# A change to a kernel

A Trainium2 kernel in raw Bass. Each change is traced through the code before it is run; then its result is given, and at the end why.

## The inputs

From the reference program:

~~~python
D_MODEL = 1024
BATCH = 1
SEQ = 256
DEPTH = 4
N_MIXERS = 3
MEM_LEN = 256
BLOCK = 128
ROPE_THETA = 10000.0
NEG = -1e30
LN_EPS = 1e-5
RMS_EPS = 1e-6
A_HEADS = 16
A_KV_HEADS = 4
A_HEAD_DIM = 64
A_WINDOW = 128
LRU_WIDTH = D_MODEL
LRU_BLOCKS = 4
LRU_BLOCK_W = LRU_WIDTH // LRU_BLOCKS
LRU_CONV = 4
LRU_C = 8.0
C_HEADS = 8
C_NOPE = 128
C_ROPE = 64
C_V = 128
C_Q_RANK = 384
C_KV_RANK = 256
X_HEADS = 4
X_HEAD_DIM = D_MODEL // X_HEADS
D_FF = 2816
FFN_CONV = 3
ALPHA = (2.0 * DEPTH) ** 0.25
BETA = (8.0 * DEPTH) ** -0.25
N_A = (DEPTH + 2) // 3
N_B = (DEPTH + 1) // 3
N_C = DEPTH // 3
DEPTH_2 = 2
HEAD_DIM = 64
N_HEADS_TOTAL = D_MODEL // HEAD_DIM
N_MEM_HEADS = 4
N_MIX_HEADS = N_HEADS_TOTAL - N_MEM_HEADS
D_MIX = N_MIX_HEADS * HEAD_DIM
D_MEMQ = N_MEM_HEADS * HEAD_DIM
MEM_TOKENS = 256
CONV_WIDTH = 3
Q_BLOCK = 128
DILATED_BRANCHES = ((128, 1), (512, 4), (2048, 16))
N_MIXERS_2 = 2
N_A_LAYERS = (DEPTH_2 + 1) // 2
N_B_LAYERS = DEPTH_2 // 2
NORM_EPS = 1e-6
def setup_inputs(seed=0):
    out = dict(first_inputs(seed))
    for name, value in second_inputs(seed + 1).items():
        if name != "x":
            out[name + "_2"] = value
    return out
def setup_inputs(seed=0):
    import zlib
    import numpy as np
    out = dict(_drawn_inputs(seed))
    spreads = {}
    factors = {'a_sinks': 4.158,
     'b_conv_b': 6.776,
     'b_b_rgate': 8.0,
     'b_b_igate': 8.0,
     'c_q_norm': 8.0,
     'c_kv_norm': 8.0,
     'f_conv_b': 8.0,
     'norm_mem_2': 4.576,
     'conv_b_2': 2.719}
    for name, (base, spread) in spreads.items():
        noise = np.random.default_rng([zlib.crc32(name.encode()), seed]).standard_normal(out[name].shape)
        drawn = base * np.exp(spread * noise) if base else spread * noise
        out[name] = __import__('jax').numpy.asarray(drawn.astype(out[name].dtype))
    for name, factor in factors.items():
        out[name] = (out[name] * factor).astype(out[name].dtype)
    return out
~~~

## The kernel

This version passes the check below. Parts that the changes do not touch are left out, as marked.

~~~python
from contextlib import ExitStack
import concourse.bass as bass
from concourse import mybir
F32 = mybir.dt.float32
F32R = mybir.dt.float32r
ACT = mybir.ActivationFunctionType
ALU = mybir.AluOpType
AX = mybir.AxisListType.X
P = 128
SEQ = 256
TB = SEQ // P
D = 1024
KT = D // P
# ... lines 14 to 21 left out
A_HEADS, A_KV, HD = 16, 4, 64
C_HEADS, C_NOPE, C_ROPE, C_V, C_QR, C_KVR = 8, 128, 64, 128, 384, 256
X_HEADS, X_HD = 4, 256
LRU_TAPS, LRU_C = 4, 8.0
MIX_HEADS, MEM_HEADS = 12, 4
D_MIX, D_MEMQ = MIX_HEADS * HD, MEM_HEADS * HD
# ... lines 28 to 33 left out
SIGNALS = (
# ... lines 35 to 63 left out
LOADS = ("mem_in", "const_in", "par_in", "x_in", "rows_in", "mask_in", "small_in", "tri_in", "mem2_in", "stored")
def rows(ap, n=P):
    return ap.rearrange("(k p) n -> p k n", p=n)
class Signals:
    def __init__(self, nc, ctx):
        self.of = {n: ctx.enter_context(nc.semaphore(n)) for n in SIGNALS + LOADS}
        self.landed = [ctx.enter_context(nc.semaphore(f"w_landed{s}")) for s in range(RAW)]
    def __getitem__(self, name):
        return self.of[name]
class Memory:
    def __init__(self, nc, ctx, t):
        sbuf = lambda name, shape, dt=F32: ctx.enter_context(nc.sbuf_tensor(name, shape, dt))
        self.raw = sbuf("w_raw", [P, RAW, UNIT])
        self.hi = sbuf("w_hi", [P, RING, UNIT], F32R)
        self.lo = sbuf("w_lo", [P, RING, UNIT], F32R)
        self.psum = ctx.enter_context(nc.psum_tensor("psum", [P, 8, BANK], F32))
        self.x_tok = sbuf("x_tok", [P, TB, D])
        self.n_tok = sbuf("n_tok", [P, TB, D])
        self.xt = [sbuf(f"xt_{part}", [P, KT, SEQ], F32R) for part in ("hi", "lo")]
        self.hid = [sbuf(f"hid_{part}", [P, 2, SEQ], F32R) for part in ("hi", "lo")]
        self.gain_row = sbuf("gain_row", [P, D])
        self.bias_row = sbuf("bias_row", [P, D])
        self.third_row = sbuf("third_row", [P, D])
        self.ident = sbuf("ident", [P, P])
        self.rope_cos = sbuf("rope_cos", [P, TB, HD])
        self.rope_sin = sbuf("rope_sin", [P, TB, HD])
        self.mask = sbuf("mask", [P, P + SEQ])
        self.mem_kt = sbuf("mem_kt", [P, KT, SEQ])
        self.mem_v = sbuf("mem_v", [P, TB, D])
        self.qt = sbuf("qt", [P, KT, SEQ])
        self.kt = sbuf("kt", [P, KT, SEQ])
        self.v = sbuf("v", [P, TB, D])
        self.qrt = sbuf("qrt", [P, 4, SEQ])
        self.krt = sbuf("krt", [P, 2, SEQ])
        self.e = sbuf("e", [P, 2, 2, TB * SEQ])
        self.pt = sbuf("pt", [P, 2, 2, TB * SEQ])
        self.tok = sbuf("tok", [P, TB, D])
        self.swap = self.n_tok[:, 1, BANK:2 * BANK]
        self.stat = sbuf("stat", [P, 2, 4, 4])
        self.norm = sbuf("norm", [P, 32])
        self.neg_half = sbuf("neg_half", [P, 2])
        self.small = sbuf("small", [P, 8, 24])
        self.parameters(t, sbuf)
    def parameters(self, t, sbuf):
# ... lines 108 to 111 left out
        for name, w, b, depth in (("f", t["f_conv_w"], t["f_conv_b"], DEPTH),
                                  ("g", t["conv_w_2"], t["conv_b_2"], DEPTH_2)):
            for l in range(depth):
                taps = tile(w[l])
                batches.append(((name, l), [taps[0:half]]))
                batches.append((None, [taps[half:TAPS * 2 * FT], vec(b[l])]))
        batches.append(("lru", [tile(t["b_conv_w"][0]), tile(t["b_conv_b"]), tile(t["b_b_rgate"]),
                                tile(t["b_b_igate"]), tile(t["b_lambda"])]))
        stage = self.e[:].rearrange("p a b n -> p (a b n)")
        self.par = sbuf("par", [P, sum(a.shape[0] for _, parts in batches for a in parts)])
        self.par_loads, self.par_turns, at = [], [], 0
        for j, (name, parts) in enumerate(batches):
# ... lines 124 to 126 left out
            for a in parts:
                self.par_loads.append((stage[r:r + a.shape[0], j * P:(j + 1) * P], a))
                r += a.shape[0]
            self.par_turns.append((stage[0:r, j * P:(j + 1) * P], r, at))
# ... lines 131 to 134 left out
    def mixer_keys(self, i):
        return self.kt[:, i, :] if i < KT else self.mem_kt[:, i - KT + MEM_HEADS, :]
    def quad(self, k):
        return self.psum[:, k, :].rearrange("p (a n) -> p a n", a=4)
    def pair(self, k):
        return self.psum[:, k, :].rearrange("p (a n) -> p a n", a=2)
KEYS = {True: (slice(0, P), slice(P, P + SEQ)), False: (slice(0, SEQ), slice(SEQ, 2 * SEQ))}
# ... lines 142 to 144 left out
HALF = KT // 2
# ... lines 146 to 151 left out
class Attention:
    def __init__(self, heads, per, tiles, mask, scale, sink=False, decay=False):
        self.heads, self.per, self.tiles = heads, per, tiles
# ... lines 155 to 162 stand in the diff
        return 2 + (i if self.of.per == 2 else self.g % 2)
    def turn_bank(self, i):
        return 4 + (i if self.of.per == 2 else self.g % 2)
# ... lines 166 to 178 stand in the diff
CROSS = Attention(X_HEADS, 1, 2, False, X_HD ** -0.5)
FORGETTING = Attention(MIX_HEADS, 2, 1, True, 1.0, decay=True)
DILATED = Attention(MIX_HEADS, 2, 1, True, HD ** -0.5)
MEMORY = Attention(MEM_HEADS, 2, 1, False, HD ** -0.5)
# ... lines 183 to 191 left out
class Engine:
    def __init__(self, nc, m, s, t, counts):
        self.nc, self.m, self.s, self.t, self.counts = nc, m, s, t, counts
        self.made, self.passed = {}, {}
# ... lines 196 to 201 stand in the diff
        n = self.made[name] = self.made.get(name, 0) + 1
        self.counts[(name, *which)] = (name, n)
# ... lines 204 to 219 left out
    def nothing(self, *args):
        pass
    def fill_first(self, fill, c):
        fill(self, c)
    start = memory_keys_values = turn_params = first_features = second_memory = end = nothing
    norm_rows = norm_part = norm_scale = add_part = add_scale = norm_finish_last = norm_to_features = nothing
    next_gains = sums_to = second_memory_norm = second_memory_features = nothing
    sliding_start = query_half = rotate_query_half = turn_query_half = keep_query_half = recurrent_block = nothing
    latent_start = latent_keys = keep_latent_keys = latent_query = keep_latent_query = nothing
    cross_start = cross_queries = keep_cross_queries = cross_query = keep_cross_query = nothing
    forgetting_start = forgetting_tiles = nothing
    keep_forgetting_tiles = dilated_start = late_queries = turn_late_queries = keep_late_queries = nothing
    late_keys = turn_late_keys = keep_late_keys = memory_queries = keep_memory_queries = nothing
    scores = shift = exponentials = normalise = transposes = probabilities = values = output = nothing
    sum_unit = out_finish = feed_forward = fill_last = nothing
def attend(e, groups, fill, settle):
    n = len(groups)
    e.scores(groups[0])
    for c in range(n + 4):
        e.fill_first(fill, c)
        if c < n:
            e.shift(groups[c])
        if 1 <= c <= n:
            e.normalise(groups[c - 1])
        e.fill_last(fill, c)
        if c + 1 < n:
            e.scores(groups[c + 1])
        if 2 <= c <= n + 1:
            e.values(groups[c - 2])
        if 1 <= c <= n:
            e.transposes(groups[c - 1])
        if 3 <= c < n + 3:
            e.output(groups[c - 3])
        if c < n:
            e.exponentials(groups[c])
# ... lines 255 to 270 stand in the diff
        e.sum_unit(1, (0,))
    elif c == 6:
        e.sum_unit(1, (1,))
        e.sum_unit(2)
    elif c == 7:
        e.sum_unit(3)
def sliding(e, j):
    def fill(e, c):
        if c < 2:
            e.query_half(c)
        elif c == 2:
            e.rotate_query_half()
        elif c == 3:
            e.turn_query_half()
# ... lines 285 to 291 stand in the diff
            e.latent_keys(c + 2)
            e.latent_query(c + 2)
        wide_sums(e, c)
    def settle(e, c):
        if c < 2:
# ... lines 297 to 303 stand in the diff
            e.cross_query(3, 0)
            e.cross_query(3, 1)
        wide_sums(e, c)
    def settle(e, c):
# ... lines 308 to 310 left out
    e.cross_query(2, 0)
    e.cross_queries()
# ... lines 313 to 329 stand in the diff
            e.late_queries()
        elif c == 1:
# ... lines 332 to 348 stand in the diff
    e.memory_keys_values()
    e.turn_params()
    e.first_features()
    for l in range(DEPTH):
        last = l == DEPTH - 1
        e.stage(f"mix{l}")
        e.norm_rows(l, 0)
        if l % 3 == 0:
# ... lines 357 to 363 stand in the diff
        e.out_finish(e.norm_part, e.norm_scale, (f"mix{l}", "norm"))
        e.stage(f"cross{l}")
# ... lines 366 to 394 left out
class Sync(Engine):
# ... lines 396 to 412 left out
    def features(self, w, col0, tiles):
        for j in range(tiles):
            self.unit_in(rows(w)[:, :, col0 + j * P:col0 + (j + 1) * P])
    def tokens(self, w, col0, n, part=None):
        kn = 2 if n > 256 else 4 if n > P else KT
        first, last = part or (0, KT // kn)
        for j in range(first * kn, last * kn, kn):
# ... lines 420 to 474 left out
    def sum_unit(self, j, bs=(0, 1), c=0):
        if 0 in bs:
            self.unit_in(rows(self.w_out)[:, 2 * j:2 * j + 2, c * BANK:(c + 1) * BANK])
    def out_finish(self, part, scale, key):
        for j in range(KT // 2):
            self.sum_unit(j, c=1)
# ... lines 481 to 483 left out
    def forgetting_start(self):
        w = self.w = self.t["w_in_fox_2"][0]
        self.tokens(w, 3 * D_MIX, MIX_HEADS)
# ... lines 487 to 494 stand in the diff
            self.features(self.w, part * D_MIX + g * P, 1)
    def dilated_start(self):
        w = self.w = self.t["w_in_dil_2"][0]
        self.tokens(w, 0, BANK)
# ... lines 499 to 504 stand in the diff
    def late_keys(self):
        self.tokens(self.w, D_MIX + BANK, D_MIX - BANK)
    def memory_queries(self):
        self.features(self.w, 3 * D_MIX, D_MEMQ // P)
# ... lines 509 to 528 left out
class Tensor(Engine):
# ... lines 530 to 537 left out
    def take(self, k, n):
# ... lines 539 to 541 left out
        return [x[:, s, 0:k * n].rearrange("p (k n) -> p k n", k=k) for x in (self.m.hi, self.m.lo)]
# ... lines 543 to 546 left out
    def product(self, out, stat, mov, first, last):
        self.eng.matmul(out, stat[0], mov[0], start=first, stop=False)
# ... lines 549 to 556 left out
    def feature_out(self, out, unit, operand=None):
        hi, lo = unit
        n = hi.shape[1]
        for k in range(n):
            ins = self.product(out, (hi[:, k, :], lo[:, k, :]), (operand or self.operand)(k), k == 0, k == n - 1)
        return ins
    def project_features(self, what, tiles):
# ... lines 564 to 566 left out
        units = [self.take(KT, P) for _ in ks]
        for j in range(KT):
            for a, ((hi, lo), k) in enumerate(zip(units, ks)):
                ins = self.product(self.m.psum[:, k, 0:SEQ], (hi[:, j, :], lo[:, j, :]), self.operand(j),
# ... lines 571 to 575 left out
        for j in range(2, tiles, 2):
            k = 4 + (j // 2 + 1) % 4
            self.claim(k)
            for a in range(2):
                self.used(self.feature_out(self.m.pair(k)[:, a, :], self.take(KT, P)), "made", self.tag, what, j)
            self.free[k] = ("kept", self.tag, what, j)
    def project_tokens(self, what, ks, n, by="kept", part=None):
        kn = 2 if n > 256 else 4 if n > P else KT
        first, last = part or (0, KT // kn)
        if first == 0:
# ... lines 586 to 595 left out
    def token_products(self, k, n, b, u, unit):
        hi, lo = unit
# ... lines 598 to 604 left out
        units = []
# ... lines 606 to 621 left out
        src = self.m.x_tok if key[1] == "norm" or key[0] == "first" else self.m.n_tok if key[1] == "applied" else self.m.tok
# ... lines 623 to 673 left out
        for i, (src, r, _) in enumerate(self.m.par_turns):
# ... lines 675 to 681 left out
    def sliding_start(self, j):
# ... lines 683 to 691 left out
        def scored(g):
            self.wait_ge("kept", self.tag, "k_t", 2)
            self.wait_ge("kept", self.tag, f"q{g // 4}_t", g % 4 // 2 * 2)
# ... lines 695 to 698 left out
        def valued(g):
            self.wait_ge("kept", self.tag, "v", TB - 1)
# ... lines 701 to 708 left out
    def recurrent_block(self):
# ... lines 710 to 721 left out
        def sigmoids(blk):
            self.h = (self.tag, blk)
            for q in range(2):
                k = 6 + q
                self.claim(k)
                hi, lo = self.take(2, 2 * P)
# ... lines 728 to 741 left out
    def latent_start(self):
# ... lines 743 to 760 left out
        for g in range(2):
            k = 6 + g
            self.claim(k)
            hi, lo = self.take(3, 4 * C_ROPE)
# ... lines 765 to 773 left out
        def scored(g):
            self.wait_ge("kept", self.tag, "qr_t", g // 2 * 2)
            self.wait_ge("kept", self.tag, "q", g)
# ... lines 777 to 780 left out
        def valued(g):
            self.wait_ge("kept", self.tag, "v", g)
        self.ways = {LATENT: (scored, score, valued,
                              lambda h: [(h % 2, 0, C_V, lambda c: m.v[:, c, h * C_V:(h + 1) * C_V])])}
    def latent_keys(self, g):
# ... lines 786 to 790 left out
        hi, lo = self.take(2, 2 * kvw)
        for a in range(2):
            cs = slice(a * kvw, a * kvw + C_NOPE)
            ins = self.feature_out(m.pair(ks[0])[:, a, :], (hi[:, :, cs], lo[:, :, cs]), self.hidden)
        self.up(ins, "made", self.tag, "k", g)
        self.free[ks[0]] = ("kept", self.tag, "k", g)
        out = m.pair(ks[1])
        part = lambda a, q: a[:, q, :].rearrange("p (h d) -> p h d", h=2)[:, :, C_NOPE:kvw]
        for b in range(TB):
            for q in range(2):
                ins = self.product(out[:, b, :].rearrange("p (h d) -> p h d", h=2),
                                   self.hidden(q, slice(b * P, (b + 1) * P)),
                                   (part(hi, q), part(lo, q)), q == 0, q == 1)
        self.used(ins, "made", self.tag, "v", g)
        self.free[ks[1]] = ("kept", self.tag, "v", g)
    def latent_query(self, g):
        k = 4 + g
        self.claim(k)
        hi, lo = self.take(3, 2 * C_NOPE)
        for a in range(2):
            cs = slice(a * C_NOPE, (a + 1) * C_NOPE)
            ins = self.feature_out(self.m.pair(k)[:, a, :], (hi[:, :, cs], lo[:, :, cs]))
# ... lines 813 to 824 left out
    def cross_start(self, l):
        m = self.m
        per = X_HD // P
        def scored(g):
            self.wait_ge("kept", self.tag, "q", g)
# ... lines 830 to 834 left out
        def valued(g):
            self.wait_ge("kept", "start", "v1", TB - 1)
# ... lines 837 to 839 left out
        self.ways = {CROSS: (scored, score, valued, value)}
        self.project_blocks("first", (6, 7), BANK)
    def cross_queries(self):
        m = self.m
        for j in range(2):
            k = (4, 6)[j]
            self.claim(k)
            for b in range(TB):
                self.wait_ge("kept", self.tag, "first", b)
                for a in range(2):
                    c = (2 * j + a) * P
                    ins = self.eng.transpose(m.pair(k)[:, a, b * P:(b + 1) * P], m.n_tok[:, b, c:c + P], m.ident[:])
            self.up(ins, "made", self.tag, "q", j)
            self.free[k] = ("kept", self.tag, "q", j)
    def cross_query(self, j, a):
# ... lines 855 to 857 left out
        self.used(self.feature_out(self.m.pair(k)[:, a, :], self.take(KT, P)), "made", self.tag, "q", j)
        self.free[k] = ("kept", self.tag, "q", j)
# ... lines 860 to 866 stand in the diff
            for b in range(TB):
                ins = score(h - group.first, b, self.m.psum[:, k, KEYS[mask][b]])
            self.up(ins, "scored", self.tag, h)
            self.free[k] = ("masked", self.tag, h) if mask else ("exps", self.tag, group.g)
    def transposes(self, group):
        m, mask = self.m, group.of.mask
        for i, h in enumerate(group.heads):
# ... lines 874 to 876 left out
            for c, (cols, q0) in enumerate(TURNED[mask]):
                for b in range(q0 // P, TB):
                    first = KEYS[mask][b].start + c * P
                    ins = self.eng.transpose(m.psum[:, k, cols.start + b * P - q0:cols.start + (b + 1) * P - q0],
                                             m.e[:, group.g % 2, i, first:first + P], m.ident[:])
            self.up(ins, "probs_turned", self.tag, h)
            self.free[k] = ("probs", self.tag, h)
    def values(self, group):
# ... lines 885 to 891 stand in the diff
                for c, (cols, q0) in enumerate(TURNED[group.of.mask]):
                    ins = self.eng.matmul(m.psum[p0:p0 + wide, k, slot * SEQ + q0:(slot + 1) * SEQ], vals(c),
                                          m.pt[:, group.g % 2, i, cols], start=c == 0, stop=c == TB - 1)
        self.up(ins, "valued", self.tag, group.g)
        self.free[k] = ("ready", (self.tag, "out"), group.tile0)
    def memory_way(self):
        m = self.m
        def scored(g):
            self.wait_ge("kept", self.tag, "k", D_MEMQ // P - 2)
            self.wait_ge("kept", self.tag, "qm", 0)
# ... lines 902 to 904 left out
        def valued(g):
            self.wait_ge("kept", self.tag, "mv", TB - 1)
        return scored, score, valued, lambda h: [(0, (h % 2) * HD, HD, lambda c: m.mem_v[:, c, h * HD:(h + 1) * HD])]
# ... lines 908 to 910 left out
    def sum_unit(self, j, bs=(0, 1)):
        if 0 in bs:
# ... lines 913 to 923 stand in the diff
    def out_finish(self, part, scale, key):
        for b in range(TB):
            self.claim(b + 2)
        units = []
        def products(b, j):
            hi, lo = units[j]
            for k in (2 * j, 2 * j + 1):
                ins = self.product(self.m.psum[:, b + 2, :], self.out_tile(k, slice(b * P, (b + 1) * P)),
                                   (hi[:, k % 2, :], lo[:, k % 2, :]), k == 0, k == KT - 1)
            return ins
        for j in range(KT // 2):
            units.append(self.take(2, BANK))
# ... lines 936 to 955 left out
    def feed_forward(self, params, silu_half, memory):
        m = self.m
        def up_half(q, half):
# ... lines 959 to 961 left out
            self.used(self.feature_out(m.pair(k)[:, half, :], self.take(KT, P)), "made", self.tag, q)
            self.free[k] = ("conv", self.tag, q)
        def turned_tile(q):
            k = TILE_BANKS[q % 4]
            self.claim(k)
            for half in range(2):
                for b in range(TB):
                    self.wait_ge("kept", self.tag, "first", b)
                    c = (2 * half + q) * P
                    ins = self.eng.transpose(m.pair(k)[:, half, b * P:(b + 1) * P], m.n_tok[:, b, c:c + P],
# ... lines 972 to 974 left out
        def down_part(q, unit, b, c, first, last):
            cs, tb = slice(c * BANK, (c + 1) * BANK), slice(b * P, (b + 1) * P)
            stat = [x[:, q % 2, tb] for x in m.hid]
            for x, y in ((0, 0), (0, 1), (1, 0)):
                ins = self.eng.matmul(m.psum[:, b + 2 * c, :], stat[x], unit[y][:, 0, cs],
                                      start=first and x == y == 0, stop=last and x == 1)
            return ins
        self.project_blocks("first", (6, 7), BANK)
# ... lines 983 to 998 left out
        units = [self.take(1, D) for _ in range(2)]
# ... lines 1000 to 1014 left out
    def forgetting_start(self):
        m = self.m
        H = MIX_HEADS
        self.project_tokens("f", (4, 5), H, "masked")
# ... lines 1019 to 1026 stand in the diff
        self.wait_ge("pool", "ones")
        self.wait_ge("vec", self.tag, "log_f")
        self.claim(6)
        out = m.psum[:, 6, 0:2 * H]
        self.eng.matmul(out[:, 0:H], tri, lf[:, 0:H], start=True, stop=True)
# ... lines 1032 to 1038 stand in the diff
            self.wait_ge("kept", self.tag, "qk", g)
        def score(h, b, out):
# ... lines 1041 to 1044 left out
        self.ways = {FORGETTING: (scored, score, self.valued_2, self.value_2), MEMORY: self.memory_way()}
    def feature_pair(self, what, k, j):
        self.claim(k)
        for a in range(2):
# ... lines 1049 to 1055 stand in the diff
        return [(0, (h % 2) * HD, HD, lambda c: self.m.v[:, c, h * HD:(h + 1) * HD])]
    def tok_half(self, h):
        return lambda b, i: self.m.tok[:, b, h * BANK + i * P:h * BANK + (i + 1) * P]
    def dilated_start(self):
        m = self.m
        self.project_tokens("q0", (4, 5), BANK, "rotated")
        self.project_tokens("k0", (6, 7), BANK, "rotated")
        self.turn_tokens("q0", self.tok_half(0), 4, (0, 1))
# ... lines 1064 to 1069 stand in the diff
            return self.eng.matmul(out, m.qt[:, h // 2, b * P:(b + 1) * P], m.mixer_keys(h)[:, 0:out.shape[1]],
                                   start=True, stop=True)
        self.ways = {DILATED: (scored, score, self.valued_2, self.value_2), MEMORY: self.memory_way()}
    def late_queries(self):
        self.project_tokens("q1", (0, 1), D_MIX - BANK, "rotated")
    def turn_late_queries(self):
        self.turn_tokens("q1", self.tok_half(0), 2, (0,))
    def late_keys(self):
        self.project_tokens("k1", (6, 7), D_MIX - BANK, "rotated")
    def turn_late_keys(self):
        self.turn_tokens("k1", self.tok_half(1), 2, (1,))
    def memory_queries(self):
        self.feature_pair("qm", 0, 0)
class Splitter(Engine):
    total = 0
    split_next = 0
    def units(self, n=1):
        for _ in range(n):
            self.unit += 1
            last = min(self.unit - 1 + AHEAD, self.total - 1)
            if self.limit is not None:
                last = min(last, self.limit)
            while self.split_next <= last:
                self.split(self.split_next)
                self.split_next += 1
    def units_of(self, n):
        self.units(KT // (2 if n > 256 else 4 if n > P else KT))
class Scalar(Splitter):
    def split(self, u):
# ... lines 1099 to 1103 left out
        self.up(self.eng.copy(self.m.hi[:, s, :], self.m.raw[:, u % RAW, :]), "w_hi", u)
    def keep(self, copies, *which, scale=None):
        for dst, src in copies:
# ... lines 1107 to 1116 left out
    def project_features(self, what, tiles, dst, scale=None):
# ... lines 1118 to 1122 left out
        for j in range(2, tiles, 2):
            self.units(2)
            self.wait_ge("made", self.tag, what, j)
            self.keep(self.copies(dst, m.pair(4 + (j // 2 + 1) % 4), j, 2), what, j, scale=scale)
# ... lines 1127 to 1131 left out
    def split_banks(self, after, dst, tiles):
        for j in range(0, tiles, 2):
            nt = min(2, tiles - j)
            self.wait_ge("turned", self.tag, after, j)
            self.up(self.eng.copy(dst[0][:, j:j + nt, :], self.m.pair(4 + j // 2)[:, 0:nt, :]),
                    "x_hi", self.tag, after, j)
    def split_half(self, key, b, h):
        self.wait_ge("turned", key, b, h)
        self.up(self.eng.copy(self.m.xt[0][:, h * HALF:(h + 1) * HALF, b * P:(b + 1) * P],
# ... lines 1141 to 1146 left out
    def keep_first(self):
        for b in range(TB):
            self.units(2)
            self.wait_ge("made", self.tag, "first", b)
            self.keep([(self.m.n_tok[:, b, 0:BANK], self.m.psum[:, 6 + b, :])], "first", b)
    def turn_tokens(self, what, dst, tiles, ks, scale=None):
# ... lines 1153 to 1166 left out
        for i, (_, r, at) in enumerate(self.m.par_turns):
# ... lines 1168 to 1309 left out
    def output(self, group):
        self.wait_ge("valued", self.tag, group.g)
        src = self.m.pair(group.value_bank())[:, 0:group.of.tiles, :]
        self.up(self.eng.copy(self.m.xt[0][:, group.ts, :], src), "x_hi", self.tag, "out", group.tile0)
    def exponentials(self, group):
        m, a, s = self.m, group.of, group.g % 2
        keys = KEYS[a.mask]
# ... lines 1317 to 1338 left out
    def sum_unit(self, j, bs=(0, 1)):
        if 0 in bs:
            self.units()
# ... lines 1342 to 1370 left out
    def feed_forward(self, params, silu_half, memory):
        m = self.m
        col = lambda o: m.par[:, m.col[params] + o:m.col[params] + o + 1]
        def tile(q):
            s = q % 2
            out = [m.pair(TILE_BANKS[q % 4])[:, half, :] for half in range(2)]
# ... lines 1377 to 1417 left out
    def forgetting_start(self):
        m = self.m
        ab = m.small[:, 1, :]
        self.units_of(MIX_HEADS)
        self.wait_ge("vec", self.tag, "f_abs")
        self.up(self.eng.activation(ab, ab, ACT.Exp, scale=-1.0), "act", self.tag, "f_exp")
        self.project_tokens("v0", (6, 7), BANK, lambda b: m.v[:, b, 0:BANK])
        self.project_tokens("v1", (2, 3), D_MIX - BANK, lambda b: m.v[:, b, BANK:D_MIX])
# ... lines 1426 to 1440 stand in the diff
                   for h in range(2)], "qk", g)
    def dilated_start(self):
# ... lines 1443 to 1445 left out
        self.wait_ge("vec", self.tag, "zeroed")
        self.turn_tokens("q0", m.qt[:, 0:4, :], 4, (0, 1), DILATED.scale)
# ... lines 1448 to 1453 stand in the diff
    def keep_late_queries(self):
        self.turn_tokens("q1", self.m.qt[:, 4:6, :], 2, (0,), DILATED.scale)
    def keep_late_keys(self):
        self.turn_tokens("k1", lambda i: self.m.mixer_keys(8 + i), 2, (1,))
    def memory_queries(self):
        self.units(2)
    def keep_memory_queries(self):
        self.wait_ge("made", self.tag, "qm", 0)
        self.keep([(self.m.qrt[:, 0:2, :], self.m.pair(0))], "qm", 0)
class Vector(Splitter):
    fill_first = Engine.nothing
    def fill_last(self, fill, c):
        fill(self, c)
    def split(self, u):
        s = u % RING
        self.wait_ge("w_hi", u)
        self.up(self.eng.tensor_tensor(self.m.lo[:, s, :], self.m.raw[:, u % RAW, :],
                                       self.m.hi[:, s, :].bitcast(F32), ALU.subtract), "w_lo", u)
# ... lines 1472 to 1477 left out
    def low(self, dst, src, hi, tag, what, j, nt):
        self.wait_ge("x_hi", tag, what, j)
        n = self.up(self.eng.tensor_tensor(dst, src, hi.bitcast(F32), ALU.subtract), "ready", (tag, what), j)
# ... lines 1481 to 1485 left out
    def split_banks(self, after, dst, tiles):
        hi, lo = dst
        for j in range(0, tiles, 2):
            nt = min(2, tiles - j)
            self.low(lo[:, j:j + nt, :], self.m.pair(4 + j // 2)[:, 0:nt, :], hi[:, j:j + nt, :],
                     self.tag, after, j, nt)
        self.call("ready", self.made["ready"], "ready", (self.tag, after), "hid")
    def split_half(self, key, b, h):
        hi, lo = (x[:, h * HALF:(h + 1) * HALF, b * P:(b + 1) * P] for x in self.m.xt)
        self.wait_ge("x_hi", key, b, h)
        n = self.up(self.eng.tensor_tensor(lo, self.m.quad(turn_bank(key, b, h)), hi.bitcast(F32), ALU.subtract),
                    "ready", key, "bank", b, h)
        for j in range(h * HALF, (h + 1) * HALF):
# ... lines 1499 to 1512 left out
    def first_features(self):
        self.split_turned(("first", None))
    def zero_padding(self, tiles, *which):
        for half in range(2):
            ins = self.eng.memset(tiles[(1 - half) * HD:(2 - half) * HD, half:tiles.shape[1]:2, :], 0.0)
# ... lines 1518 to 1520 left out
        src = src.rearrange("p (h d) -> p h d", d=HD)
# ... lines 1522 to 1537 left out
    def sliding_start(self, j):
# ... lines 1539 to 1549 left out
        for b in range(TB):
            keys = m.tok[:, b, 0:2 * kw].rearrange("p (h c d) -> p h c d", c=2, d=HD)
# ... lines 1552 to 1562 left out
    def recurrent_block(self):
# ... lines 1564 to 1598 left out
        def gated(j):
            pair = slice(2 * j, 2 * j + 2)
# ... lines 1601 to 1625 left out
        for j in range(KT // 2):
            if j >= 2:
                gated(j)
            pair = slice(2 * j, 2 * j + 2)
            self.wait_ge("prod", self.tag, "gated", j)
            self.low(m.xt[1][:, pair, :], u[:, pair, :], m.xt[0][:, pair, :], self.tag, "out", 2 * j, 2)
# ... lines 1632 to 1647 left out
    def latent_start(self):
# ... lines 1649 to 1666 left out
        for g in range(2):
            self.units()
            self.wait_ge("made", self.tag, "qr", g)
            for b in range(TB):
                dst = m.tok[:, b, g * SEQ:(g + 1) * SEQ].rearrange("p (h d) -> p h d", h=4)
                self.up(self.rope(m.pair(6 + g)[:, b, :], 4, b, dst), "rotated", self.tag, "qr", g)
# ... lines 1673 to 1682 left out
    def output(self, group):
        hi, lo = self.m.xt
        self.low(lo[:, group.ts, :], self.m.pair(group.value_bank())[:, 0:group.of.tiles, :], hi[:, group.ts, :],
                 self.tag, "out", group.tile0, group.of.tiles)
    def shift(self, group):
        m, a, s = self.m, group.of, group.g % 2
        keys = KEYS[a.mask]
# ... lines 1690 to 1692 left out
        csum = m.norm[:, 8:8 + 2 * MIX_HEADS]
# ... lines 1694 to 1697 left out
        for i, h in enumerate(group.heads):
            src, e = m.psum[:, group.score_bank(i), :], m.e[:, s, i, :]
            self.wait_ge("scored", self.tag, h)
# ... lines 1701 to 1707 stand in the diff
                for b in range(TB):
                    ins = self.eng.tensor_reduce(mx[:, TB * i + b:TB * i + b + 1], e[:, keys[b]], AX, ALU.max)
            elif a.mask:
                for b in range(TB):
                    ins = self.eng.tensor_tensor_reduce(
                        e[:, keys[b]], src[:, keys[b]], m.mask[:, keys[b]], 1.0, LEAST, ALU.add, ALU.max,
# ... lines 1714 to 1729 left out
    def normalise(self, group):
        m, a, s = self.m, group.of, group.g % 2
# ... lines 1732 to 1742 left out
    def sum_unit(self, j, bs=(0, 1)):
        if 0 in bs:
            self.units()
# ... lines 1746 to 1830 left out
    def feed_forward(self, params, silu_half, memory):
        m = self.m
        col = lambda o: m.par[:, m.col[params] + o:m.col[params] + o + 1]
        def tile(q):
            s = q % 2
            out = [m.pair(TILE_BANKS[q % 4])[:, half, :] for half in range(2)]
            self.wait_ge("base", self.tag, q)
            first = []
            for d in range(1, TAPS):
                for half in (silu_half, 1 - silu_half):
                    cv = m.qt[:, 2 * s + half, :]
                    if d > 1:
                        self.after(first.pop(0))
# ... lines 1844 to 1846 left out
                    if d < TAPS - 1:
                        first.append(self.step(ins))
# ... lines 1849 to 1878 left out
    def forgetting_start(self):
        m = self.m
        H = MIX_HEADS
# ... lines 1882 to 1893 left out
        self.wait_ge("act", self.tag, "f_exp")
        self.after(self.log1p(ab, s, w8))
# ... lines 1896 to 1902 stand in the diff
        self.after(self.step(self.eng.tensor_copy(csum, m.psum[:, 6, 0:2 * H]), self.tag, "sums"))
# ... lines 1904 to 1910 stand in the diff
        self.zero_padding(self.m.kt, self.tag, "zeroed")
        self.units_of(BANK)
        self.rotated_tokens("q0", (4, 5), BANK, 0)
        self.units_of(BANK)
# ... lines 1915 to 1920 stand in the diff
        self.rotated_tokens("q1", (0, 1), D_MIX - BANK, 0)
    def late_keys(self):
        self.units_of(D_MIX - BANK)
        self.wait_ge("turned", self.tag, "k0", 2)
        self.rotated_tokens("k1", (6, 7), D_MIX - BANK, 1)
    def memory_queries(self):
        self.units(2)
class Pool(Engine):
# ... lines 1929 to 1935 left out
        self.before, self.mask_read = ("x_in",), None
        self.up(self.eng.memset(m.neg_half[:], -0.5), "pool", "neg_half")
        self.wait_ge("pool", "neg_half")
        for dst, src in ((m.ident[:], t["c_ident"]), (m.rope_cos[:], rows(t["c_cos"])),
                         (m.rope_sin[:], rows(t["c_sin"]))):
            self.load(dst, src, "const_in")
        self.wait_ge("mem_in")
        for dst, src in m.par_loads:
# ... lines 1944 to 1954 left out
    def load_mask(self, name, heads):
        m, src = self.m, self.t[name]
        if self.mask_read is not None:
            self.wait_ge(*self.mask_read)
        self.mask_read = ("masked", self.tag, heads - 1)
        self.load(m.mask[:, 0:P], src[0:P, 0:P], "mask_in", self.tag)
        self.load(m.mask[:, P:P + SEQ], src[P:SEQ, :], "mask_in", self.tag)
# ... lines 1962 to 1982 left out
    def sliding_start(self, j):
        m = self.m
        self.load_mask("c_mask_window", A_HEADS)
# ... lines 1986 to 1996 left out
    def latent_start(self):
        m = self.m
        self.load_mask("c_mask_causal", C_HEADS)
# ... lines 2000 to 2006 left out
    def next_gains(self):
# ... lines 2008 to 2013 left out
        elif self.tag == "gated0":
# ... lines 2015 to 2019 left out
    def second_memory_norm(self, l):
# ... lines 2021 to 2029 left out
            self.row(m.third_row[:], t["norm_mix_2"][0], "ffn3", "x")
        else:
# ... lines 2032 to 2045 stand in the diff
    for e in engines:
        program(e)
# ... lines 2048 to 2063 left out
def shape_constants():
# ... lines 2065 to 2073 left out
    return {
# ... lines 2075 to 2079 left out
        "c_mask_causal": np.where(d >= 0, f(0), neg).astype(f),
        "c_mask_dilated": np.where(count > 0, np.log(np.maximum(count, 1)), neg).astype(f),
# ... lines 2082 to 2098 left out
~~~

## The check

Each version is built for the chip and then run in the instruction-level simulator with its race detector on. The run must end, and the outputs must be finite and agree with the reference within bounds. A version can fail by a data race, a semaphore race, a deadlock, NaN or inf, wrong values, a read of memory that it has not written, or a refusal by the build. The simulator fills memory that was never written with NaN and refuses most reads of bytes that still belong to an earlier tile. The race detector takes semaphore waits and drains, with what follows from them, as order. Queue order serves between TensorE's matmuls and transposes, except in the row-tile case below; on another engine it does not order a compute instruction's write after an earlier compute instruction's read, whatever the distance. It also counts as data races, when nothing orders them, two engines on one PSUM bank and 32-partition quadrant, reads included; two matmuls from different row tiles of one tiling mode into one bank and quadrant; and two Pool instructions in which different Q7 cores both read or both write the same 16 partitions, the cores being counted from each operand's start partition. A wait on an engine's compute instruction covers its earlier compute instructions. Most reads of SBUF or PSUM bytes last written under another tensor's name are refused, padding included.

## Change 1, to the kernel above

~~~diff
--- before.py
+++ after.py
@@ -155,8 +155,8 @@
         self.mask, self.scale, self.sink, self.decay = mask, scale, sink, decay
         self.groups = heads // per
 class Group:
-    def __init__(self, g, of, first, head, tile0):
-        self.g, self.of, self.first, self.tile0 = g, of, first, tile0
+    def __init__(self, g, local, of, first, head, tile0):
+        self.g, self.local, self.of, self.first, self.tile0 = g, local, of, first, tile0
         self.heads = range(head, head + of.per)
         self.ts = slice(tile0, tile0 + of.tiles)
     def score_bank(self, i):
@@ -166,13 +166,12 @@
     def value_bank(self):
         return 6 + self.g % 2
 def groups_of(*attentions):
-    out, head, tile = [], 0, 0
-    for a in attentions:
+    out, head = [], 0
+    for a, tile0 in attentions:
         first = head
-        for _ in range(a.groups):
-            out.append(Group(len(out), a, first, head, tile))
+        for j in range(a.groups):
+            out.append(Group(len(out), j, a, first, head, tile0 + j * a.tiles))
             head += a.per
-            tile += a.tiles
     return out
 SLIDING = Attention(A_HEADS, 2, 1, True, HD ** -0.5, sink=True)
 LATENT = Attention(C_HEADS, 2, 2, True, (C_NOPE + C_ROPE) ** -0.5)
@@ -196,6 +195,7 @@
         self.dry = isinstance(nc, Nothing)
         self.unit = 0
         self.limit = None
+        self.order = range(HALF)
         self.tag = self.x = self.h = "start"
     def up(self, ins, name, *which):
         ins.then_inc(self.s[name], 1)
@@ -255,16 +255,20 @@
         settle(e, c)
         if 1 <= c <= n:
             e.probabilities(groups[c - 1])
-def narrow_sums(e, c):
+def narrow_sums(e, c, units=(0, 1, 2, 3)):
+    if c == 0:
+        e.order = units
     if c in (5, 7):
-        e.sum_unit((c - 5) // 2)
+        e.sum_unit(units[(c - 5) // 2])
     elif c == 9:
-        e.sum_unit(2, (0,))
+        e.sum_unit(units[2], (0,))
     elif c == 10:
-        e.sum_unit(2, (1,))
+        e.sum_unit(units[2], (1,))
     elif c == 11:
-        e.sum_unit(3)
+        e.sum_unit(units[3])
 def wide_sums(e, c):
+    if c == 0:
+        e.order = range(HALF)
     if c == 4:
         e.sum_unit(0)
     elif c == 5:
@@ -285,7 +289,7 @@
             e.keep_query_half()
         narrow_sums(e, c)
     e.sliding_start(j)
-    attend(e, groups_of(SLIDING), fill, Engine.nothing)
+    attend(e, groups_of((SLIDING, 0)), fill, Engine.nothing)
 def latent(e):
     def fill(e, c):
         if c < 2:
@@ -297,7 +301,7 @@
             e.keep_latent_keys(c + 2)
             e.keep_latent_query(c + 2)
     e.latent_start()
-    attend(e, groups_of(LATENT), fill, settle)
+    attend(e, groups_of((LATENT, 0)), fill, settle)
 def cross(e, l):
     def fill(e, c):
         if c == 0:
@@ -313,17 +317,19 @@
     e.cross_query(2, 1)
     e.keep_cross_queries()
     e.keep_cross_query(2)
-    attend(e, groups_of(CROSS), fill, settle)
+    attend(e, groups_of((CROSS, 0)), fill, settle)
 def forgetting(e):
     def fill(e, c):
         if c < 3:
-            e.forgetting_tiles(c + 3)
-        narrow_sums(e, c)
+            e.forgetting_tiles(2 * c)
+            e.forgetting_tiles(2 * c + 1)
+        narrow_sums(e, c, (3, 0, 1, 2))
     def settle(e, c):
         if c < 3:
-            e.keep_forgetting_tiles(c + 3)
+            e.keep_forgetting_tiles(2 * c)
+            e.keep_forgetting_tiles(2 * c + 1)
     e.forgetting_start()
-    attend(e, groups_of(FORGETTING, MEMORY), fill, settle)
+    attend(e, groups_of((MEMORY, D_MIX // P), (FORGETTING, 0)), fill, settle)
 def dilated(e):
     def fill(e, c):
         if c == 0:
@@ -332,17 +338,15 @@
             e.late_keys()
             e.turn_late_queries()
         elif c == 2:
-            e.memory_queries()
             e.turn_late_keys()
-        narrow_sums(e, c)
+        narrow_sums(e, c, (3, 0, 1, 2))
     def settle(e, c):
         if c == 1:
             e.keep_late_queries()
         elif c == 2:
             e.keep_late_keys()
-            e.keep_memory_queries()
     e.dilated_start()
-    attend(e, groups_of(DILATED, MEMORY), fill, settle)
+    attend(e, groups_of((MEMORY, D_MIX // P), (DILATED, 0)), fill, settle)
 def program(e):
     e.stage("start")
     e.start()
@@ -357,7 +361,8 @@
             sliding(e, l // 3)
         elif l % 3 == 1:
             e.recurrent_block()
-            for j in range(KT // 2):
+            e.order = range(HALF)
+            for j in e.order:
                 e.sum_unit(j)
         else:
             latent(e)
@@ -487,8 +492,6 @@
         for c, n in ((0, BANK), (BANK, D_MIX - BANK)):
             self.tokens(w, 2 * D_MIX + c, n)
         self.features(w, 3 * D_MIX + MIX_HEADS, D_MEMQ // P)
-        for g in range(3):
-            self.forgetting_tiles(g)
         self.w_out = self.t["w_out_2"][0]
     def forgetting_tiles(self, g):
         for part in range(2):
@@ -499,6 +502,7 @@
         self.tokens(w, D_MIX, BANK)
         for c, n in ((0, BANK), (BANK, D_MIX - BANK)):
             self.tokens(w, 2 * D_MIX + c, n)
+        self.memory_queries()
         self.w_out = self.t["w_out_2"][1]
     def late_queries(self):
         self.tokens(self.w, BANK, D_MIX - BANK)
@@ -860,7 +864,7 @@
     def scores(self, group):
         scored, score, _, _ = self.ways[group.of]
         mask = group.of.mask
-        scored(group.g)
+        scored(group.local)
         for i, h in enumerate(group.heads):
             k = group.score_bank(i)
             self.claim(k)
@@ -885,7 +889,7 @@
         m, k = self.m, group.value_bank()
         _, _, valued, value = self.ways[group.of]
         self.claim(k)
-        valued(group.g)
+        valued(group.local)
         for i, h in enumerate(group.heads):
             self.wait_ge("probs", self.tag, h)
             for slot, p0, wide, vals in value(h - group.first):
@@ -913,11 +917,12 @@
             self.out_unit = self.take(2, BANK)
         hi, lo = self.out_unit
         for b in bs:
-            if j == 0:
+            if j == self.order[0]:
                 self.claim(b)
             for k in (2 * j, 2 * j + 1):
                 ins = self.product(self.m.psum[:, b, :], self.out_tile(k, slice(b * P, (b + 1) * P)),
-                                   (hi[:, k % 2, :], lo[:, k % 2, :]), k == 0, k == KT - 1)
+                                   (hi[:, k % 2, :], lo[:, k % 2, :]), k == 2 * self.order[0],
+                                   k == 2 * self.order[-1] + 1)
         if 1 in bs:
             self.used(ins, "summed", self.tag, 1, 0)
             self.call("w_used", self.made["w_used"], "summed", self.tag, 0, 0)
@@ -1019,8 +1024,6 @@
         self.project_tokens("v0", (6, 7), BANK)
         self.project_tokens("v1", (2, 3), D_MIX - BANK)
         self.feature_pair("qm", 0, 0)
-        for g in range(2):
-            self.forgetting_tiles(g)
         tri, ones = m.swap[:, 0:P], m.swap[:, P:2 * P]
         lf = m.small[:, 6, :]
         self.wait_ge("tri_in")
@@ -1032,7 +1035,6 @@
         self.eng.matmul(out[:, H:2 * H], tri, lf[:, H:2 * H], start=True, stop=False)
         self.up(self.eng.matmul(out[:, H:2 * H], ones, lf[:, 0:H], start=False, stop=True), "made", self.tag, "sums")
         self.free[6] = ("vec", self.tag, "sums")
-        self.forgetting_tiles(2)
         self.turn_tokens("c", lambda b, i: m.tok[:, b, 0:P], 1, (7,))
         def scored(g):
             self.wait_ge("kept", self.tag, "c_t", 0)
@@ -1049,7 +1051,7 @@
             self.used(self.feature_out(self.m.pair(k)[:, a, :], self.take(KT, P)), "made", self.tag, what, j)
         self.free[k] = ("kept", self.tag, what, j)
     def forgetting_tiles(self, g):
-        self.feature_pair("qk", (1, 4, 5, 0, 1, 0)[g], g)
+        self.feature_pair("qk", 1 - g % 2, g)
     def valued_2(self, g):
         self.wait_ge("kept", self.tag, "v0" if g < 4 else "v1", TB - 1)
     def value_2(self, h):
@@ -1064,6 +1066,7 @@
         self.project_tokens("v0", (4, 5), BANK)
         self.turn_tokens("k0", self.tok_half(1), 4, (2, 3))
         self.project_tokens("v1", (6, 7), D_MIX - BANK)
+        self.memory_queries()
         def scored(g):
             self.wait_ge("kept", self.tag, f"k{g // 4}_t", g % 4 // 2 * 2)
         def score(h, b, out):
@@ -1426,15 +1429,12 @@
         self.memory_queries()
         self.keep_memory_queries()
         self.wait_ge("vec", self.tag, "zeroed")
-        for g in range(3):
-            self.forgetting_tiles(g)
-            self.keep_forgetting_tiles(g)
         self.turn_tokens("c", m.krt, 1, (7,))
     def forgetting_tiles(self, g):
         self.units(2)
     def keep_forgetting_tiles(self, g):
         m = self.m
-        src = m.pair((1, 4, 5, 0, 1, 0)[g])
+        src = m.pair(1 - g % 2)
         self.wait_ge("made", self.tag, "qk", g)
         self.eng.activation(m.qt[:, g, :], src[:, 0, :], ACT.Copy, scale=HD ** -0.5)
         self.keep([(m.mixer_keys(2 * g + h)[h * HD:(h + 1) * HD, :], src[h * HD:(h + 1) * HD, 1, :])
@@ -1448,6 +1448,8 @@
         self.project_tokens("v0", (4, 5), BANK, lambda b: m.v[:, b, 0:BANK])
         self.turn_tokens("k0", m.mixer_keys, 4, (2, 3))
         self.project_tokens("v1", (6, 7), D_MIX - BANK, lambda b: m.v[:, b, BANK:D_MIX])
+        self.memory_queries()
+        self.keep_memory_queries()
     def late_queries(self):
         self.units_of(D_MIX - BANK)
     late_keys = late_queries
@@ -1701,7 +1703,7 @@
             if a.decay:
                 for b in range(TB):
                     ins = self.eng.scalar_tensor_tensor(
-                        e[:, keys[b]], src[:, keys[b]], csum[:, b * MIX_HEADS + h:b * MIX_HEADS + h + 1],
+                        e[:, keys[b]], src[:, keys[b]], csum[:, b * MIX_HEADS + h - group.first:b * MIX_HEADS + h - group.first + 1],
                         m.mask[:, keys[b]], ALU.add, ALU.add)
                 self.up(ins, "masked", self.tag, h)
                 self.wait_ge("masked", self.tag, h)
@@ -1896,7 +1898,7 @@
         self.step(self.eng.tensor_tensor(lf, neg, s, ALU.subtract), self.tag, "log_f")
         self.units(3)
         self.units_of(D_MIX - BANK)
-        self.units(2 + 4)
+        self.units(2)
         csum, neg_c = m.norm[:, 8:8 + 2 * H], m.tok[:, :, 0:P]
         self.step(self.eng.memset(neg_c, 0.0))
         self.wait_ge("made", self.tag, "sums")
@@ -1904,7 +1906,6 @@
         for b in range(TB):
             self.up(self.eng.tensor_scalar(neg_c[:, b, 0:H], csum[:, b * H:(b + 1) * H], -1.0, None, ALU.mult),
                     "rotated", self.tag, "c")
-        self.units(2)
     def forgetting_tiles(self, g):
         self.units(2)
     def dilated_start(self):
@@ -1915,6 +1916,7 @@
         self.rotated_tokens("k0", (6, 7), BANK, 1)
         self.units_of(BANK)
         self.units_of(D_MIX - BANK)
+        self.units(2)
     def late_queries(self):
         self.units_of(D_MIX - BANK)
         self.wait_ge("turned", self.tag, "q0", 2)
@@ -2032,14 +2034,14 @@
             self.row(m.bias_row[:], t["norm_final_2"], "gated1", "x")
     def forgetting_start(self):
         m, t = self.m, self.t
-        self.load_mask("c_mask_causal", MIX_HEADS)
+        self.load_mask("c_mask_causal", MEM_HEADS + MIX_HEADS)
         self.tok_turned = ("turned", self.tag, "c", 0)
         self.wait_ge("turned", (f"ffn{DEPTH - 1}", "applied"), 1, 1)
         self.load(m.swap[:, 0:P], t["c_triangle"], "tri_in")
         self.load(m.small[:, 4, 0:MIX_HEADS], t["b_forget_2"][0].partition_broadcast(P), "small_in", self.tag)
         self.up(self.eng.memset(m.swap[:, P:2 * P], 1.0), "pool", "ones")
     def dilated_start(self):
-        self.load_mask("c_mask_dilated", MIX_HEADS)
+        self.load_mask("c_mask_dilated", MEM_HEADS + MIX_HEADS)
 def write(nc, m, s, t, counts, total):
     Splitter.total = total
     engines = [kind(nc, m, s, t, counts) for kind in (Sync, Tensor, Scalar, Vector, Pool)]
~~~

### Trace

1. The diff, hunk by hunk.
- `Group` gains `local`. `groups_of` takes (attention, tile0) pairs and gives `tile0 + j * a.tiles`.
- `Engine.order` starts as `range(HALF)`. `narrow_sums` takes `units` and sets `e.order` at c == 0. `wide_sums` and the recurrent path reset it.
- Forgetting: MEMORY runs first; tile pairs 2c and 2c+1 move into fill/settle 0 to 2, on PSUM banks `1 - g % 2`; unit order is (3, 0, 1, 2).
- Dilated: MEMORY runs first; the qm projection (bank 0, qrt) moves from fill 2 to the start.
- Sync, Tensor, Scalar and Vector unit counts follow.
- `scored`/`valued` receive `group.local`; the csum column becomes `h - group.first`.
- `sum_unit` start, stop and claim follow `order`.
- Pool: `load_mask` gets 16 heads.

2. Group numbers. `D_MIX // P` = 6. MEMORY: g 0, 1; heads 0..3; `first` = 0; tiles 6, 7. The mixer: g 2..7; local 0..5; heads 4..15; `first` = 4; tiles 0..5. SLIDING gives g = local 0..7 and tiles 0..7. LATENT and CROSS give tile0 0, 2, 4, 6. The tiles equal the old layout of the concatenated output, so the rows of w_out still match.

3. Are the sum units ready in time? `e.output(groups[c - 3])` emits tile 6 at c=3, 7 at c=4, 0 at c=5 and so on to 5 at c=10. Unit 3 (tiles 6, 7) is summed at c=5, unit 0 at c=7 after tiles 0, 1 (c=5, 6), unit 1 at c=9/10 after tiles 2, 3 (c=7, 8), unit 2 at c=11 after tiles 4, 5 (c=9, 10). On Tensor the fill runs earliest in an iteration, and every needed output was emitted in an earlier one.

4. Accumulation. The first product has k = 6 = `2 * self.order[0]`, so it starts the group; k = 7 and k = 0..5 add; stop falls at k = 5 = `2 * 2 + 1`. One start per bank clears written-bits once, as the Trainium skill's PSUM page requires of an accumulation group. For `range(4)` the values are 0 and 7, as before. Could a stale `order` reach another stage? Every attend begins with c = 0, where either sums function sets it; the recurrent path sets it explicitly. `out_finish` still indexes 0..3 with its own flags.

5. Does an output overwrite features still being projected? `output` copies into `m.xt[0][:, group.ts, :]`, and the projections presumably read xt through `self.operand`. The first output is at c=3 and waits `"valued"` of group 0. Tensor issues `values(groups[0])` at c=2, after fill 2 with tiles 4 and 5. A wait on an engine's compute instruction covers its earlier compute instructions, so the last qk products precede the overwrite. The same holds for dilated, whose last projection is at fill 1.

6. Forgetting tiles against scores. Settle c keeps qk 2c and 2c+1. Scores of local 0 are issued at Tensor's c=1 and wait qk 0 (settle 0); local 2 at c=3 waits qk 2 (settle 1); local 5 at c=6 waits qk 5 (settle 2). Scalar reaches settle c after `exponentials(groups[c])`, which needs scores issued at iteration c-1. No circle appears.

7. Banks 0 and 1. At c=0 g=0 takes bank 1 and g=1 bank 0. At c=1 g=2 claims bank 1, whose `free` is `("kept", tag, "qk", 0)` from settle 0. At c=2 g=4 waits kept qk 2. The sums claim them at c=5, freed by kept qk 5 and qk 4. Scalar's `m.pair(1 - g % 2)` names the same banks. Bank 0 before that holds qm, kept in the start. Scores use 2, 3, turns 4, 5, values 6, 7, so no bank is shared unclaimed.

8. Weight units in forgetting. Sync: f 1, v0 4, v1 2, qm 2 = 9, then 4 in each of fills 0 to 2. Tensor takes f, v0, v1, qm in that order. Scalar counts 1+4+2+2. Vector's printed tail falls from 3+2+6+2 to 3+2+2, a drop of 6, which is exactly three removed tiles. The fills add 2 per tile on each splitter. The take order agrees with the load order.

9. Could the doubled fill deadlock the splitters? Vector's fill c comes after shift(c), which needs scores issued at Tensor's c-1, and normalise(c-1), which needs Scalar's exponentials at c-1. Neither needs Tensor's fill c. Tensor's fill c needs settle c-1 only. In the start, the removed blocks stood between `sums` and `c`; Tensor's sums wait log_f, Vector waits sums, Tensor turns c after `"rotated"`, Scalar then keeps it. None of these used a removed wait: those covered banks 1, 4 and 5, whose later users claim through `free`.

10. Dilated. Sync loads q0, k0, v0, v1, qm; Tensor takes them in that order; Scalar and Vector add 2 units in the start. `feature_pair("qm", 0, 0)` claims bank 0, last used by the q0 turn that Scalar keeps before k0 and v1. In fill 0 q1 claims banks 0 and 1 after qm is kept. qrt is written in the start, and memory scores wait `"kept", "qm", 0`. The last readers of qrt are the previous layer's memory scores, whole stages back.

11. Dilated keys: local 0..3 wait k0_t. Local 4 is g=6, scored at c=5, and waits k1_t kept at settle 2; keep of q1 is earlier on Scalar. `valued_2` uses local `g < 4` for v0, heads 0..7, 512 columns. That matches v's layout.

12. Head indices. `score(h - group.first)` and `value(h - group.first)` are relative; first = 4 is even, so `h % 2` parity survives. csum is `b * 12 + h - 4`, 0..23 within the 24 columns. "scored", "masked" and "probs" remain absolute and consistent across engines.

13. Mask lifetime. `mask_read` becomes `("masked", tag, 15)`, the last mixer head, which is masked in both stages. Head 11 would have come too early, so the widened count is the needed one.

14. Is the first masked group still ordered behind the mask load, and behind the transposes of e from group 0? Group 2's shift writes `m.e[:, 0]`, which Tensor's transposes of memory heads 0, 1 read at c=1. The lines that wait in `shift` before the loop are left out; no printed line shows a dependence on g == 0. Head distance two groups back is 4 in either kind, since both have `per` 2. Nothing printed shows a fault here, though this closes only partly.

15. Memory keys and values: `scored` waits kept "k" and `valued` kept "mv" under the stage's tag. Neither projection is in the printed starts or fills of these two mixers, so it lies outside the attend; its exact line is left out. mem_kt tiles 4..7 receive heads 8..11, apart from the memory heads' keys, judging by `i - KT + MEM_HEADS`.

16. Weighing. No printed line yields a fault: unit order, flags, indices and claims agree across engines. The riskiest new access is the qk projection at c=2 beside the reuse of xt by `output`; `self.wait_ge("valued", self.tag, group.g)` closes it. The residue is the left-out waits of `shift` for a masked group that is no longer first. The forecast is a pass.

Verdict before the run: it passes the check (chance of passing: 79 in 100).

### Result

The version passed the check. It also gave the right result on a Trainium2 chip.

## Why change 1 passed

A near version failed with a data race:

~~~text
RaceCondition: Single-core race (core 0)
WRITE(xt_hi) without proper synchronization with prior op READ(xt_hi) which is PE instruction #9257, but this WRITE is only synchronized with PE instructions through #9238.
Prior Instruction I-11739 :  PE Matmult out=[dt.float32@psum_set:[[4096, 128], [1, 256]]] in=[dt.float32r@xt_hi_set+1536:[[2048, 128], [1, 256]], dt.float32r@w_hi_set+5888:[[8192, 128], [1, 128]]] start_tensor_calc=False stop_tensor_calc=False tile_size=(128, 128) tile_position=(0, 0) 
Current Instruction I-18303 : ACT TensorCopy wait:S[valued]>=37 out=[dt.float32r@xt_hi_set+1536:[[2048, 128], [1, 256]]] in=[dt.float32@psum_set+3072:[[4096, 128], [1, 256]]]  update:S[x_hi]++1
~~~

From that version to this one:

~~~diff
--- before.py
+++ after.py
@@ -267,16 +267,4 @@
     elif c == 11:
         e.sum_unit(units[3])
-def late_sums(e, c):
-    units = (3, 0, 1, 2)
-    if c == 0:
-        e.order = units
-    if c in (6, 7):
-        e.sum_unit(units[c - 6])
-    elif c == 9:
-        e.sum_unit(units[2], (0,))
-    elif c == 10:
-        e.sum_unit(units[2], (1,))
-    elif c == 11:
-        e.sum_unit(units[3])
 def wide_sums(e, c):
     if c == 0:
@@ -333,10 +321,12 @@
 def forgetting(e):
     def fill(e, c):
-        if c < 6:
-            e.forgetting_tiles(c)
-        late_sums(e, c)
+        if c < 3:
+            e.forgetting_tiles(2 * c)
+            e.forgetting_tiles(2 * c + 1)
+        narrow_sums(e, c, (3, 0, 1, 2))
     def settle(e, c):
-        if c < 6:
-            e.keep_forgetting_tiles(c)
+        if c < 3:
+            e.keep_forgetting_tiles(2 * c)
+            e.keep_forgetting_tiles(2 * c + 1)
     e.forgetting_start()
     attend(e, groups_of((MEMORY, D_MIX // P), (FORGETTING, 0)), fill, settle)
@@ -350,5 +340,5 @@
         elif c == 2:
             e.turn_late_keys()
-        late_sums(e, c)
+        narrow_sums(e, c, (3, 0, 1, 2))
     def settle(e, c):
         if c == 1:
~~~

The place most easily broken is `xt_hi`. `forgetting_tiles` still reads it as projection input, while `output` overwrites it with attention results. MEMORY now runs first with `tile0` 6, so the first `output`, at c=3, replaces tile 6. It waits only `self.wait_ge("valued", self.tag, group.g)` for group 0, and Tensor issues that at c=2, after the c=2 fill.

What keeps it right is `if c < 3:` with `e.forgetting_tiles(2 * c)` and `e.forgetting_tiles(2 * c + 1)`. All six tiles are issued by c=2, ahead of those values on the same TensorE queue. The task's check says that a wait on an engine's compute instruction covers its earlier compute instructions, and the Trainium skill's TensorE page says that matmuls complete in program order.

The near version had `if c < 6:` with one tile per trip, so tiles 3 to 5 came after the awaited values. Its message fits: the ACT write at `xt_hi_set+1536` is tile 6 (6 × 256), its source `psum_set+3072` is bank 6 (6 × 512), group 0's value bank. It is ordered through PE #9238, but PE #9257 reads the same tile. That read likely belongs to the c=3 fill; the message does not name the trip.

Moving sums from `late_sums` to `narrow_sums` does not order these accesses.

The trace in hindsight. The forecast was right. Step 5 decided it: "the last qk products precede the overwrite" is the ordering that the near version lacked. Step 9 is false in "Tensor's fill c needs settle c-1 only": fill 0 has no settle before it, and its second tile claims bank 0, which is freed by kept `qm` from the start, as step 7 itself has it. Its "the removed blocks stood between `sums` and `c`" is false too: on Tensor the first two removed tiles stood before the `sums` matmuls, and on Vector four of the removed units came before the wait for `sums` and two after the `rotated` steps of `c`. The conclusion of no circle survives.

Step 14 rested on left-out waits in `shift`, step 15 on a left-out memory projection, and step 10's last readers of `qrt` on a left-out score line. The passing run settles these doubts for the simulator, and the correct chip result settles that run.

To carry over. When attention groups are reordered so that outputs overwrite a buffer still used as projection input, check that every projection reading it is issued on TensorE before the values instruction whose semaphore the first output waits on.
